# A change to a kernel

A Trainium2 kernel in raw Bass. Each change is traced through the code before it is run; then its result is given, and at the end why.

## The inputs

From the reference program:

~~~python
D_MODEL = 1024
BATCH = 1
SEQ = 1024
DEPTH = 1
DEC_BATCH = 8
DEC_SEQ = 4
PAST_LEN = 4096
PAGE_SIZE = 128
C_CONV = D_MODEL
CONV_WIDTH = 31
N_HEADS = 8
QK_NOPE = 128
QK_ROPE = 64
V_DIM = 128
Q_LORA = 384
KV_LORA = 256
ROPE_THETA = 10000.0
Q_BLOCK = 128
ATTN_SCALE = (QK_NOPE + QK_ROPE) ** -0.5
D_FF = 2816
FFN_CONV_WIDTH = 3
DN_ALPHA = (2.0 * DEPTH) ** 0.25
DN_BETA = (8.0 * DEPTH) ** -0.25
LN_EPS = 1e-5
RMS_EPS = 1e-6
SPLIT_Q = 2 * C_CONV
SPLIT_KV = SPLIT_Q + Q_LORA
SPLIT_KR = SPLIT_KV + KV_LORA
SPLIT_GATE = SPLIT_KR + QK_ROPE
IN_WIDTH = SPLIT_GATE + 2 * D_MODEL
POOL_NUM, POOL_DEN = 5, 4
kernel_name = 'hybrid_conformer_mla_convffn_deepnorm_step'
~~~

The reference program's inputs, by name, type and shape:

~~~text
x_prompt: float32 [1, 1024, 1024]
x_sample: float32 [8, 4, 1024]
cache_kv_latent: float32 [1, 320, 128, 256]
cache_k_rope: float32 [1, 320, 128, 64]
state_conv: float32 [1, 8, 30, 1024]
state_ffn_conv: float32 [1, 8, 2, 5632]
page_table: int32 [8, 32]
w_in: float32 [1, 1024, 4800]
b_in: float32 [1, 4800]
conv_dw_w: float32 [1, 31, 1024]
conv_dw_b: float32 [1, 1024]
conv_ln_g: float32 [1, 1024]
conv_ln_b: float32 [1, 1024]
w_conv_out: float32 [1, 1024, 1024]
q_norm_g: float32 [1, 384]
w_uq: float32 [1, 384, 1536]
kv_norm_g: float32 [1, 256]
w_uk: float32 [1, 256, 8, 128]
w_uv: float32 [1, 256, 8, 128]
w_mla_out: float32 [1, 1024, 1024]
w_mix_out: float32 [1, 1024, 1024]
ln1_g: float32 [1, 1024]
ln1_b: float32 [1, 1024]
w_up: float32 [1, 1024, 5632]
ffn_dw_w: float32 [1, 3, 5632]
ffn_dw_b: float32 [1, 5632]
w_down: float32 [1, 2816, 1024]
ln2_g: float32 [1, 1024]
ln2_b: float32 [1, 1024]
~~~

## The kernel

This version passes the check below. Parts that the changes do not touch are left out, as marked.

~~~python
from contextlib import ExitStack
import numpy as np
import concourse.bass as bass
from concourse import mybir
F32 = mybir.dt.float32
F32R = mybir.dt.float32r
BF16 = mybir.dt.bfloat16
I32 = mybir.dt.int32
ALU = mybir.AluOpType
ACT = mybir.ActivationFunctionType
AX = mybir.AxisListType
P = 128
D = 1024
S = 1024
NB, NT = 8, 4
NS = NB * NT
T = S + NS
CW = 31
FW = 3
H = 8
DN, DR, DV = 128, 64, 128
QL, KL = 384, 256
PAST, PAGE = 4096, 128
# ... lines 24 to 32 left out
NEG = -1.0e30
MT = D // P
CH = T // 3
KT = D // P
FT = F // P
HALO = CW - 1
KEEP = HALO + NS
V_A, V_GL, V_Q, V_KV, V_KR = 0, 8, 16, 19, 21
V_GA, V_GB, V_CB, V_LG, V_LB, V_QG, V_KG, V_FB = 22, 30, 38, 46, 54, 62, 65, 67
# ... lines 42 to 44 left out
def program(nc, A, O):
    ctx = ExitStack()
    with ctx:
        base0 = (nc.sbuf_base + 63) // 64 * 64
        top = nc.sbuf_usable_end
        def at(name, shape, dt, off):
            size = int(np.prod(shape[1:])) * (2 if dt == BF16 else 4)
            assert base0 + off + size <= top, (name, base0 + off + size, top)
            return nc.alloc_sbuf_tensor_at(name, shape, dt, offset=base0 + off)
        def sem(name):
            return ctx.enter_context(nc.semaphore(name))
        ident = at("ident", [P, P], F32, 0)
        maskc = at("maskc", [P, P], F32, 512)
        ones = at("ones", [P, P], F32, 1024)
# ... lines 59 to 64 left out
        RAW, HL = 2, 4
        R0 = 4480
        wraw = at("wraw", [P, RAW, D], F32, R0)
# ... lines 68 to 73 stand in the diff
        u = at("u", [P, MT, T], F32, R1 + 2 * XB)
        sl = at("sl", [P, MT, T], F32R, R1 + 2 * XB)
        sh = at("sh", [P, MT, T], F32R, R1 + 3 * XB)
        Y = R1 + 3 * XB
# ... lines 78 to 84 left out
        Z = R1 + 4 * XB
# ... lines 86 to 95 left out
        psx = [ctx.enter_context(nc.psum_tensor(f"ps{n}", [P, 3, 512], F32)) for n in "ab"]
        pst = ctx.enter_context(nc.psum_tensor("pst", [P, 2, 512], F32))
# ... lines 98 to 116 left out
        rk = at("rk", [P, T], F32, X0 + 63360)
# ... lines 118 to 120 left out
        U0 = X0 + 2 * XB
# ... lines 122 to 130 left out
        knh = at("knh", [P, S], F32R, U0 + 50176)
        knl = at("knl", [P, S], F32R, U0 + 54272)
        vh = at("vh", [P, 8, P], F32R, U0 + 58368)
        vl = at("vl", [P, 8, P], F32R, U0 + 62464)
        pbuf = [at(f"pbuf{j}", [P, S], F32, Z + 16896 + j * 4096) for j in range(2)]
# ... lines 136 to 170 stand in the diff
        mgl = at("mgl", [P, MT, T], F32R, X0 + 3 * XB)
        mt = (stat, s1)
        res = at("res", [P, MT, T], F32, X0)
        frows = at("frows", [NB * (FW - 1), 2 * F], F32, X0 + XB)
        pfx = at("pfx", [P, 2 * FT, NB, FW - 1], F32, Z + 25344)
# ... lines 176 to 250 left out
        pv_done = sem("pv_done")
        o_read = sem("pv_read")
        smp_in = sem("sample_tables_in")
        idx_done = sem("page_rows_known")
# ... lines 255 to 280 stand in the diff
        vl_done = sem("v_lo_done")
        gm_in = [sem(f"gate_b_and_merged_a_in{j}") for j in range(2)]
# ... lines 283 to 314 left out
        y_b = sem("ln2_bias_done")
        y_out = [sem(f"y_out{j}") for j in range(4)]
# ... lines 317 to 328 stand in the diff
            ring[name] = (j, uses[j])
            uses[j] += 1
        U1A = list(uses)
        uses = [uses[0] + 2 * MT, uses[1] + 2 * MT]
        for k, name in enumerate(("kv0", "kv1", "mean", "kr", "q0", "var", "q1", "q2", "ya0", "ya1",
# ... lines 334 to 367 left out
        w_in_v = A["w_in"].rearrange("l (k p) c -> p (l k) c", p=P)
        w_co_v = A["w_conv_out"].rearrange("l (k p) c -> p (l k) c", p=P)
        def slot3(t, n):
            return t[:, n % t.shape[1], :].rearrange("p (k c) -> p k c", c=P)
        def split(x):
# ... lines 373 to 378 stand in the diff
            for t in range(4):
                sp.dma_start(xrow[t][:, :], A["x_prompt"][0, t * P:(t + 1) * P, :]).then_inc(x_in[t], 16)
                if t == 0:
                    sp.dma_start(ident[:, :], A["c_ident"]).then_inc(c_in, 16)
            for t in range(4, 9):
                sp.wait_ge(x_hi, t - 3)
                if t < 8:
                    sp.dma_start(xrow[t % 4][:, :], A["x_prompt"][0, t * P:(t + 1) * P, :]).then_inc(x_in[t % 4], 16)
                else:
                    sp.dma_start(xrow[0][0:NS, :], A["x_sample"].rearrange("b t c -> (b t) c")).then_inc(x_in[0], 16)
            sp.dma_start(maskc[:, :], A["c_mask"]).then_inc(c2_in, 16)
            def load(n, src):
                sp.wait_ge(lo_done, n + 1)
                sp.dma_start(slot3(wraw, n % RAW), src).then_inc(raw_in[n % RAW], 16)
# ... lines 393 to 437 left out
            with sp.Fori(0, H) as h:
                sp.wait_ge(lo_done, 2 * h + (N2 + 1))
                s0, s1_ = slot3(wraw, N2), slot3(wraw, N2 + 1)
                sp.dma_start(s0[:, 0:3, :], uq[:, :, bass.ds(h * HQ, DN)]).then_inc(raw_in[0], 16)
                for c, w, f in kr_parts:
                    sp.dma_start(s0[:, 3:6, c:c + w], uq[:, :, bass.ds(h * HQ + (DN + f), w)]).then_inc(hq_in, 16)
                sp.dma_start(s0[:, 6:8, :], uk[:, :, bass.ds(h * DN, DN)]).then_inc(hq_in, 16)
                sp.wait_ge(lo_done, 2 * h + (N2 + 2))
                sp.dma_start(s1_[:, 0:2, :], uv[:, :, bass.ds(h * DV, DV)]).then_inc(raw_in[1], 16)
# ... lines 447 to 449 left out
            def w_next(n):
# ... lines 451 to 454 left out
                else:
                    c = ((n - N5) // 2) * P + ((n - N5) % 2) * F
                    load(n, w_up_v[:, :, c:c + P])
            def merge_in(m):
                sp.dma_start(tmp[m % 2][:, :], gb_d[m]).then_inc(gm_in[m % 2], 16)
# ... lines 460 to 466 stand in the diff
                sp.wait_ge(stg_out[j], 16 * (MT + 4))
            merge_in(0)
            merge_in(1)
            for m in range(MT):
                w_next(N3 + m + 2)
# ... lines 472 to 476 left out
            sp.dma_start(frows[:, :], A["state_ffn_conv"][0].rearrange("b t c -> (b t) c")).then_inc(fr_in, 16)
# ... lines 478 to 483 left out
            def ffn_load(g, kind):
                n, ns = blk(g, kind)
                sp.wait_ge(lo_done, n + 1)
                if kind in (DOWN0, DOWN1):
                    cols = slice(0, D // 2) if kind == DOWN0 else slice(D // 2, D)
                    rows_ = slice(FT - 2, FT) if g == "last" else bass.ds(g[0] * 4 + 2 * g[1], 2)
                    dst = wraw[:, ns % RAW, :].rearrange("p (k c) -> p k c", k=2)
# ... lines 491 to 508 left out
            for t in range(9):
                n = P if t < 8 else NS
                sp.wait_ge(y_b, t + 1)
                dst = O["y_p"][0, t * P:(t + 1) * P, :] if t < 8 else O["y_s"].rearrange("b t c -> (b t) c")
# ... lines 513 to 522 left out
        def _(act):
# ... lines 524 to 551 left out
            with act.Fori(0, MT // 2) as i:
                for s in range(2):
                    m = 2 * i + s
                    for t in range(4):
# ... lines 556 to 559 left out
                        if t == 0:
# ... lines 561 to 566 left out
                            nc.scalar.activation(split(g_ext[s][:, HALO:]), acc(0), ACT.Identity,
                                                 bias=vec[:, bass.ds(m + V_A, 1)]).then_inc(free[0], 1)
                        elif t == 1:
                            act.wait_ge(w_used, 4 * m + (HL + 2))
                            nc.scalar.activation(split(sg[s][:, :]), acc(1), ACT.Sigmoid,
                                                 bias=vec[:, bass.ds(m + V_GL, 1)]).then_inc(free[1], 1)
                        else:
                            act.wait_ge(w_used, 4 * m + (HL + t + 1))
                            act.wait_ge(stg_out[t % 2], 16 * m + 16)
                            nc.scalar.activation(split(stg[t % 2][:, :]), acc(t), ACT.Sigmoid,
                                                 bias=vec[:, bass.ds(m + (V_GB if t == 2 else V_GA), 1)]
# ... lines 578 to 720 left out
            def act_head(h, s, more):
                for i in range(10):
                    if i < 8:
# ... lines 724 to 726 left out
                        src = psx[i % 2][:, :, :].rearrange("p b n -> p (b n)")[:, 0:n]
                        nc.scalar.activation(pbuf[i % 2][:, 0:n], src, ACT.Exp, bias=nmx[:, i:i + 1],
                                             accum_out=rs[:, i:i + 1]).then_inc(free[i % 2], 1)
# ... lines 730 to 741 left out
                    if i >= 3 and i % 2 == 1:
                        a_ = (i - 3) // 2
                        act.wait_ge(pv_done, 4 * h + (a_ + 2))
                        nc.scalar.activation(vt[:, bass.ds(h, 1), a_ * 2 * P:(a_ + 1) * 2 * P].rearrange("p o n -> p (o n)"),
                                             psx[a_ % 2][:, 2, 0:2 * P], ACT.Copy).then_inc(o_read, 1)
# ... lines 747 to 751 left out
            act.sem_inc(o_read, 2)
            act_project(0, 0)
            act_values(0, 0)
            with act.Fori(0, H // 2 - 1) as i:
                for s in range(2):
                    act_head(2 * i + s, s, True)
            act_head(H - 2, 0, True)
# ... lines 759 to 789 stand in the diff
            act.wait_ge(vs_read, 1)
            for m in range(MT):
                nc.scalar.activation(vth[:, m, :], vt[:, m, :], ACT.Copy).then_inc(vh_done, 1)
            for m in range(MT):
                hi(N3 + m + 2)
# ... lines 795 to 811 left out
            for m in range(MT):
                act.wait_ge(l1_n, m + 1)
                nc.scalar.activation(res[:, m, :], res[:, m, :], ACT.Identity, scale=vec[:, V_L1G + m:V_L1G + m + 1],
                                     bias=vec[:, V_L1B + m:V_L1B + m + 1]).then_inc(l1_x, 1)
# ... lines 816 to 831 left out
            def act_ffn(g):
                for kind in kinds(g):
# ... lines 834 to 849 left out
                    new = ue[v][:, FW - 1 + S:].rearrange("p (b t) -> p b t", t=NT)
# ... lines 851 to 882 left out
        def _(pool):
# ... lines 884 to 889 left out
            def lo(n):
                pool.wait_ge(hi_done, n + 1)
                nc.gpsimd.tensor_tensor(wlo[:, n % HL, :], wraw[:, n % RAW, :], whi[:, n % HL, :].bitcast(F32),
                                        ALU.subtract).then_inc(lo_done, 1)
            with pool.Fori(0, MT) as m:
                for t in range(4):
                    pool.wait_ge(hi_done, 4 * m + (t + 1))
                    nc.gpsimd.tensor_tensor(wlo[:, t, :], wraw[:, t % RAW, :], whi[:, t, :].bitcast(F32),
                                            ALU.subtract).then_inc(lo_done, 1)
# ... lines 899 to 902 left out
            with pool.Fori(0, H // 2) as i:
                for s in range(2):
                    for v, w in ((0, D), (1, 2 * P)):
                        n = N2 + 2 * s + v
                        pool.wait_ge(hi_done, 4 * i + (n + 1))
# ... lines 908 to 934 stand in the diff
                for kind in kinds(g):
                    n, ns = blk(g, kind)
                    pool.wait_ge(hi_done, n + 3)
                    nc.gpsimd.tensor_tensor(wlo[:, (ns + 2) % HL, :], wraw[:, (ns + 2) % RAW, :],
                                            whi[:, (ns + 2) % HL, :].bitcast(F32), ALU.subtract).then_inc(lo_done, 1)
# ... lines 940 to 944 left out
            for t in range(9):
                n = P if t < 8 else NS
                pool.wait_ge(y_g, t + 1)
                nc.gpsimd.tensor_tensor(yrow[t % 4][0:n, :], yrow[t % 4][0:n, :], b2[0:n, :], ALU.add).then_inc(y_b, 1)
        @block.vector
        def _(dve):
            nc.vector.memset(ones[:, :], 1.0).then_inc(ones_set, 1)
            nc.vector.memset(s1[:, :], 0.0)
            dve.sem_inc(free[0], 1)
            dve.sem_inc(free[1], 1)
            dve.sem_inc(conv_done, 2)
            for t in range(9):
                n = P if t < 8 else NS
                src = psx[t % 2][:, 0:2, :].rearrange("p b (k n) -> p (b k) n", n=P)[:, :, 0:n]
# ... lines 959 to 1114 left out
            def dve_head(h, s, more):
                for i in range(9):
# ... lines 1117 to 1124 left out
                    if i < 8:
                        dve.wait_ge(s_done, 8 * h + (i + 1))
                        src = psx[i % 2][:, :, :].rearrange("p b n -> p (b n)")[:, 0:(i + 1) * P]
                        nc.vector.reduce_max(nmx[:, i:i + 1], src, axis=AX.X, negate=True).then_inc(mx_done, 1)
# ... lines 1129 to 1140 left out
                    dve_values(h + 1, 1 - s)
            dve.sem_inc(pt_lo, 2)
            dve.wait_ge(orow_r, 10)
# ... lines 1144 to 1151 stand in the diff
                    dve_head(2 * i + s, s, True)
            dve_head(H - 2, 0, True)
# ... lines 1154 to 1232 stand in the diff
                                        ).then_inc(vl_done, 1)
            def merged_lo(m):
                dve.wait_ge(mh_done, m + 1)
                nc.vector.tensor_tensor(mgl[:, m, :], mt[m % 2][:, :], mgh[:, m, :].bitcast(F32), ALU.subtract
                                        ).then_inc(ml_done, 1)
            for m in range(MT):
                dve.wait_ge(w_used, N3 + m + HL + 1)
# ... lines 1240 to 1246 left out
                nc.vector.tensor_tensor(mt[m % 2][:, :], mt[m % 2][:, :], stg[m % 2][:, :], ALU.add).then_inc(mg_done, 1)
# ... lines 1248 to 1283 left out
            def ffn_conv(g, kind):
# ... lines 1285 to 1288 left out
                bias = vec[:, V_FB + f:V_FB + f + 1] if g == "first" else vec[:, bass.ds(f + V_FB, 1)]
# ... lines 1290 to 1294 left out
                for part_ in range(2):
                    if part_:
                        dve.wait_ge(se_set, 2 * q + (2 if v else 1))
                    for k in range(FW):
                        h = h_s if part_ else h_p
                        src = se[v][:, :, k:k + NT] if part_ else ue[v][:, k:k + S]
# ... lines 1301 to 1386 left out
        def _(pe):
# ... lines 1388 to 1485 left out
            def mm3(out, pairs, first=True, last=True):
                steps = [(w, x) for wh, wl, xh_, xl_ in pairs for w, x in ((wh, xh_), (wh, xl_), (wl, xh_))]
# ... lines 1488 to 1566 left out
            pe.sem_inc(t_done, 3)
            pe.sem_inc(pv_done, 1)
            pe_project(0, 0)
            pe_values(0, 0)
            with pe.Fori(0, H // 2 - 1) as i:
                for s in range(2):
# ... lines 1573 to 1580 stand in the diff
                if r >= 2:
                    pe.wait_ge(ql_r, r - 1)
                for v in range(4):
                    h, k = 2 * r + v // 2, v % 2
                    last = nc.tensor.transpose(pst[:, r % 2, v * P:(v + 1) * P], wukp[:, k, h * DN:(h + 1) * DN], ident[:, :])
# ... lines 1586 to 1590 left out
            for k in range(2):
                for h in range(H):
# ... lines 1593 to 1677 stand in the diff
                                            ol[:, k, :, h * NT:(h + 1) * NT], start=k == 0, stop=k == 1)
            last.then_inc(vs_done, 1)
            for m in range(MT):
                weighed(N3 + m, f"mla{m}", vth, vtl, vl_done if m == 0 else None)
# ... lines 1682 to 1757 left out
def constants():
# ... lines 1759 to 1762 left out
    rope = np.concatenate([cos, cos, -sin, sin], 0)
    mask = np.where(np.arange(P)[None, :] > np.arange(P)[:, None], NEG, 0.0).astype(np.float32)
    new = np.full((NS, NB, H, NT), NEG, np.float32)
    for b in range(NB):
# ... lines 1767 to 1775 stand in the diff
    nc = _bacc.Bacc("TRN2", target_bir_lowering=False, num_devices=1)
    arrays, ins, outs = {}, {}, {}
# ... lines 1778 to 1788 left out
~~~

## The check

Each version is built for the chip and then run in the instruction-level simulator with its race detector on. The run must end, and the outputs must be finite and agree with the reference within bounds. A version can fail by a data race, a semaphore race, a deadlock, NaN or inf, wrong values, a read of memory that it has not written, or a refusal by the build. The simulator fills memory that was never written with NaN and refuses most reads of bytes that still belong to an earlier tile.

## Change 1, to the kernel above

~~~diff
--- before.py
+++ after.py
@@ -68,6 +68,12 @@
         whi = at("whi", [P, HL, D], F32R, R0 + 8192)
         wlo = at("wlo", [P, HL, D], F32R, R0 + 24576)
         R1 = R0 + 40960
+        N1B = 4 * MT
+        N1C = N1B + 6
+        N2 = N1C + MT
+        N3 = N2 + 2 * H
+        N4 = N3 + MT
+        N5 = N4 + MT
         XB = MT * T * 4
         xh = at("xh", [P, MT, T], F32R, R1)
         xl = at("xl", [P, MT, T], F32R, R1 + XB)
@@ -136,35 +142,39 @@
         qsn = at("qsn", [P, H, NS], F32, Z + 25088)
         qsr = at("qsr", [P, H, NS], F32, Z + 26112)
         cnr = at("cnr", [NS, KL], F32, Z + 27136)
-        mnew = at("mnew", [NS, NB, H * NT], F32, Z + 28160)
+        mnew = at("mnew", [H * NT, NB, NS], F32, Z + 28160)
         cnT = at("cnT", [P, 2, NS], F32, Z + 29184)
         krT = at("krT", [DR, NS], F32, Z + 29440)
-        idx = at("idx", [P, NB, 5], I32, Z + 29568)
+        idx = at("idx", [P, NB, 4], I32, Z + 29568)
         ptb = at("ptb", [P, NB], I32, Z + 29728)
-        part = at("part", [P, 5], F32, Z + 29760)
+        part = at("part", [P, 4], F32, Z + 29760)
         nmx = at("nmx", [P, 8], F32, Z + 29792)
         rs = at("rs", [P, 8], F32, Z + 29824)
         rr = at("rr", [P, 8], F32, Z + 29856)
         HT = H * NT
         NTL = PAST // P
         cb = [at(f"cb{j}", [P, NTL, KL], F32, X0 + j * 32768) for j in range(2)]
-        kb = [at(f"kb{j}", [P, NTL, DR], F32, Z + j * 8192) for j in range(2)]
+        A0 = U0 + XB
+        rk2 = [at(f"rk{j}", [P, 512], F32R, A0 + j * 2048) for j in range(2)]
+        px = at("px", [P, NTL, HT], F32, A0 + 4096)
+        kb = at("kb", [P, NTL, DR], F32, A0 + 8192)
+        sc = [at(f"sc{j}", [HT, PAST + NS], F32, A0 + 16384 + j * 16512) for j in range(2)]
+        qc = [at(f"qc{j}", [P, 6, P], F32R, A0 + 49408 + j * 3072) for j in range(2)]
+        qall = at("qall", [P, 3, NB, HT], F32, A0 + 55552)
+        orw = at("orw", [HT, KL], F32, Z + 29888)
+        qcf = [at(f"qcf{j}", [P, 3, HT], F32, Z + 30912 + j * 384) for j in range(2)]
+        mxc = [at(f"mxc{j}", [HT, 9], F32, Z + 31680 + j * 64) for j in range(2)]
+        nms = at("nms", [HT, 2], F32, Z + 31808)
+        rsu = at("rsu", [HT, 2], F32, Z + 31840)
+        ris = at("ris", [HT, 2], F32, Z + 31872)
+        pn = at("pn", [NS, HT], F32, Z + 31904)
+        assert N3 % HL == 2
+        cth = [whi[:, j, :].rearrange("p (k n) -> p k n", k=2) for j in range(2)]
+        ctl = [wlo[:, j, :].rearrange("p (k n) -> p k n", k=2) for j in range(2)]
         wukp = at("wukp", [P, 2, H * DN], F32, X0 + 32768)
-        wukT = at("wukT", [P, H, 2, P], F32, Z + 16384)
+        wukT = at("wukT", [P, H, 2, P], F32, A0 + 16384)
         ol = at("ol", [P, 2, NB, HT], F32, X0 + 65536)
-        ct = [at(f"ct{j}", [P, 8, P], F32, U0 + 33792 + j * 4096) for j in range(2)]
-        rt = at("rt", [P, 4, P], F32, U0 + 41984)
-        px = [at(f"px{j}", [P, NTL, HT], F32, U0 + 44032 + j * 4096) for j in range(2)]
-        wuvp = at("wuvp", [P, 2, H * DV], F32, U0 + 52224)
-        qall = at("qall", [P, 4, NB, HT], F32, U0 + 60416)
-        qcur = [at(f"qcur{j}", [P, 4, HT], F32, U0 + 64512 + j * 512) for j in range(2)]
-        m1 = at("m1", [P, HT], F32, U0 + 65536)
-        bcs = at("bcs", [P, HT], F32, U0 + 65664)
-        rs1 = at("rs1", [P, HT], F32, U0 + 65792)
-        rb = at("rb", [P, HT], F32, U0 + 65920)
-        dg = at("dg", [HT, HT], F32, U0 + 66048)
-        sn = at("sn", [NS, HT], F32, U0 + 66176)
-        mxr = at("mxr", [HT, 1], F32, U0 + 66304)
+        wuvp = at("wuvp", [P, 2, H * DV], F32, A0 + 16384)
         vth = at("vth", [P, MT, T], F32R, X0)
         vtl = at("vtl", [P, MT, T], F32R, X0 + XB)
         mgh = at("mgh", [P, MT, T], F32R, U0)
@@ -255,26 +265,29 @@
         wuk_in = sem("w_uk_in")
         wuv_in = sem("w_uv_in")
         c_in_q = [[sem(f"cache{j}_in{g}") for g in range(4)] for j in range(2)]
-        k_in = [sem(f"cache_rope{j}_in") for j in range(2)]
+        k_in = [sem(f"cache_rope_in{g}") for g in range(4)]
         ql_t = sem("w_uk_transposed")
         ql_r = sem("w_uk_read")
         ql_p = sem("q_latent_done")
         ql_c = sem("q_latent_read")
         qc_done = sem("sample_queries_set")
         ct_done = sem("cache_transposed")
-        ct_c = sem("cache_latent_read")
-        ct_k = sem("cache_rope_read")
+        kr_h = sem("cache_rope_hi_done")
+        kr_l = sem("cache_rope_lo_done")
+        ct_h = sem("cache_latent_hi_done")
+        ct_l = sem("cache_latent_lo_done")
         sc_done = sem("sample_scores_done")
-        new_done = sem("new_scores_done")
-        m1_done = sem("lane_max_done")
-        mt_done = sem("lane_max_transposed")
-        dg_done = sem("max_diagonal")
-        bc_done = sem("max_broadcast")
-        sub_done = sem("scores_shifted")
+        sc_c = sem("sample_scores_copied")
+        mx_c = sem("chunk_max_done")
+        mf_done = sem("sample_max_done")
         ex_done = sem("sample_exp_done")
-        rs_done = sem("lane_sums_done")
-        spv_done = sem("sample_pv_done")
-        ol_done = sem("sample_out_done")
+        nw_done = sem("new_scores_done")
+        nw_read = sem("new_scores_read")
+        spt_done = sem("sample_prob_transposed")
+        spt_e = sem("sample_prob_read")
+        pn_e = sem("new_prob_read")
+        spv_done = sem("sample_pv_steps")
+        or_done = sem("sample_out_scaled")
         vs_done = sem("sample_v_done")
         vs_read = sem("sample_v_read")
         vh_done = sem("v_hi_done")
@@ -317,12 +330,6 @@
         kf_t = sem("ffn_rows_transposed")
         kf_r = sem("ffn_rows_read")
         ffn_out = sem("ffn_state_out")
-        N1B = 4 * MT
-        N1C = N1B + 6
-        N2 = N1C + MT
-        N3 = N2 + 2 * H
-        N4 = N3 + MT
-        N5 = N4 + MT
         uses = [5, 4]
         ring = {}
         def take(name, j):
@@ -373,6 +380,9 @@
             return x.rearrange("p (c n) -> p c n", n=CH)
         gate_cols = (0, D, C_G + D, C_G)
         kr_parts = ((0, 64, 0), (64, 32, 32), (96, 32, 0))
+        def place(j, g):
+            return (j + g + (g >= 2)) % 2
+        W = psx[1][:, 2, :]
         block = ctx.enter_context(nc.Block())
         @block.sync
         def _(sp):
@@ -460,7 +470,7 @@
                 sp.dma_start(stg[m % 2][:, :], ma_d[m]).then_inc(gm_in[m % 2], 16)
             w_next(N3)
             w_next(N3 + 1)
-            sp.wait_ge(spv_done, NB + 2)
+            sp.wait_ge(vs_done, 1)
             sp.wait_ge(ma_out[0], 16 * (MT // 2 + 1))
             sp.wait_ge(ma_out[1], 16 * (MT // 2 + 1))
             for j in range(2):
@@ -759,31 +769,51 @@
             act_head(H - 1, 1, False)
             act.wait_ge(pv_done, 4 * H + 1)
             act.dma_start(wukp[:, :, :], A["w_uk"][0].rearrange("(k p) h n -> p k (h n)", p=P)).then_inc(wuk_in, 16)
-            act.dma_start(wuvp[:, :, :], A["w_uv"][0].rearrange("(k p) h n -> p k (h n)", p=P)).then_inc(wuv_in, 16)
             hi(N3)
             hi(N3 + 1)
             for r in range(4):
                 act.wait_ge(ql_t, r + 1)
                 nc.scalar.activation(wukT[:, 2 * r:2 * r + 2, :, :].rearrange("p h k n -> p (h k n)"),
                                      pst[:, r % 2, :], ACT.Copy).then_inc(ql_r, 1)
-            def act_sample(b, j, first):
+            def evac_hi(b, j, g, first):
+                act.wait_ge(ct_done, 8 * b + (g + 1))
+                if g >= 2 or not first:
+                    act.wait_ge(sc_done, 8 * b + (g - 1))
+                nc.scalar.activation(rk2[g % 2][0:DR, :], psx[0][0:DR, 2, :], ACT.Copy).then_inc(kr_h, 1)
+                nc.scalar.activation(cth[g % 2], psx[place(j, g)][:, 0:2, :], ACT.Copy).then_inc(ct_h, 1)
+            def copy_scores(b, j, g):
+                act.wait_ge(sc_done, 8 * b + (g + 1))
+                nc.scalar.activation(sc[j][:, g * 512:(g + 1) * 512], pst[0:HT, g % 2, :], ACT.Copy).then_inc(sc_c, 1)
+            def act_exp(b, j):
+                act.wait_ge(mf_done, 2 * b + 2)
+                act.wait_ge(sc_c, 8 * b + 8)
+                nc.scalar.activation(sc[j][:, :], sc[j][:, :], ACT.Exp, bias=nms[:, j:j + 1], accum_out=rsu[:, j:j + 1]
+                                     ).then_inc(ex_done, 1)
+            def prob_read(b, x):
+                act.wait_ge(spt_done, b + 1)
+                nc.scalar.activation(px[:, :, :].rearrange("p t q -> p (t q)").rearrange("p (b n) -> p b n", b=2),
+                                     psx[x][:, 0:2, :], ACT.Copy).then_inc(spt_e, 1)
+            def act_sample(b, j, first=False):
                 for g in range(8):
-                    act.wait_ge(ct_done, 8 * b + (g + 1))
-                    act.wait_ge(sc_done, 8 * b + (g + 1))
-                    nc.scalar.activation(ct[g % 2][:, 0:8, :].rearrange("p (b k) n -> p b (k n)", b=2),
-                                         psx[g % 2][:, 0:2, :], ACT.Copy).then_inc(ct_c, 1)
-                    if g == 1 and not first:
-                        act_exp(b - 1, 1 - j)
-            def act_exp(b, j):
-                act.wait_ge(sub_done, 3 * b + 4)
-                nc.scalar.activation(px[j][:, :, :], px[j][:, :, :], ACT.Exp).then_inc(ex_done, 1)
-                nc.scalar.activation(sn[:, :], sn[:, :], ACT.Exp).then_inc(ex_done, 1)
+                    evac_hi(b, j, g, first)
+                    if g == 1:
+                        if not first:
+                            act_exp(b - 1, 1 - j)
+                        copy_scores(b, j, 0)
+                        if not first:
+                            prob_read(b - 1, (j + 2) % 2)
+                    elif g > 1:
+                        copy_scores(b, j, g - 1)
+                copy_scores(b, j, 7)
+            act.wait_ge(ql_p, 1)
             act_sample(0, 0, True)
             with act.Fori(0, NB // 2 - 1) as i:
-                act_sample(2 * i + 1, 1, False)
-                act_sample(2 * i + 2, 0, False)
-            act_sample(NB - 1, 1, False)
+                act_sample(2 * i + 1, 1)
+                act_sample(2 * i + 2, 0)
+            act_sample(NB - 1, 1)
+            act.dma_start(wuvp[:, :, :], A["w_uv"][0].rearrange("(k p) h n -> p k (h n)", p=P)).then_inc(wuv_in, 16)
             act_exp(NB - 1, 1)
+            prob_read(NB - 1, 0)
             act.wait_ge(vs_done, 1)
             nc.scalar.activation(vt[:, :, S:], pst[:, 0, 0:H * NS].rearrange("p (h n) -> p h n", h=H), ACT.Copy
                                  ).then_inc(vs_read, 1)
@@ -908,27 +938,29 @@
                         nc.gpsimd.tensor_tensor(wlo[:, n % HL, 0:w], wraw[:, v, 0:w],
                                                 whi[:, n % HL, 0:w].bitcast(F32), ALU.subtract).then_inc(lo_done, 1)
             kv_rows = A["cache_kv_latent"].rearrange("l g (a r) c -> (l g a) (r c)", r=8)
-            kr_rows = A["cache_k_rope"].rearrange("l g (a r) c -> (l g a) (r c)", r=32)
-            def gather(b, j):
-                pool.indirect_dma_start(kb[j][:, :, :].rearrange("p t c -> p (t c)"), None, kr_rows,
-                                        bass.IndirectOffsetOnAxis(ap=idx[:, b, 4:5], axis=0)
-                                        ).then_inc(k_in[j], 16)
-                for g in range(4):
-                    pool.indirect_dma_start(cb[j][:, 8 * g:8 * g + 8, :].rearrange("p t c -> p (t c)"), None, kv_rows,
-                                            bass.IndirectOffsetOnAxis(ap=idx[:, b, g:g + 1], axis=0)
-                                            ).then_inc(c_in_q[j][g], 16)
-            pool.wait_ge(idx_done, 5)
+            kr_rows = A["cache_k_rope"].rearrange("l g (a r) c -> (l g a) (r c)", r=8)
+            def gather(b, g):
+                pool.indirect_dma_start(kb[:, 8 * g:8 * g + 8, :].rearrange("p t c -> p (t c)"), None, kr_rows,
+                                        bass.IndirectOffsetOnAxis(ap=idx[:, b, g:g + 1], axis=0)).then_inc(k_in[g], 16)
+                if b >= 2:
+                    pool.wait_ge(spv_done, 6 * (b - 2) + (2, 3, 4, 6)[g])
+                pool.indirect_dma_start(cb[b % 2][:, 8 * g:8 * g + 8, :].rearrange("p t c -> p (t c)"), None, kv_rows,
+                                        bass.IndirectOffsetOnAxis(ap=idx[:, b, g:g + 1], axis=0)
+                                        ).then_inc(c_in_q[b % 2][g], 16)
+            pool.wait_ge(idx_done, 4)
             pool.wait_ge(s_done, 8 * H)
+            pool.wait_ge(pv_done, 4 * H + 1)
             pool.wait_ge(orow_out[0], 32 * 5)
             pool.wait_ge(orow_out[1], 32 * 4)
+            for g in range(4):
+                gather(0, g)
             lo(N3)
             lo(N3 + 1)
-            gather(0, 0)
             pool.wait_ge(ql_t, 4)
-            gather(1, 1)
-            for b in range(2, NB):
-                pool.wait_ge(spv_done, b + 1)
-                gather(b, b % 2)
+            for b in range(1, NB):
+                for g in range(4):
+                    pool.wait_ge(ct_done, 8 * (b - 1) + 2 * g + 2)
+                    gather(b, g)
             for n in range(N3 + 2, N5 + 2):
                 lo(n)
             def pool_ffn(g):
@@ -1144,8 +1176,8 @@
             dve_project(0, 0)
             dve_values(0, 0)
             dve.wait_ge(smp_in, 16 * 3)
-            for g in range(5):
-                nc.vector.tensor_scalar(idx[:, :, g], ptb[:, :], 16.0 if g < 4 else 4.0, part[:, g:g + 1],
+            for g in range(4):
+                nc.vector.tensor_scalar(idx[:, :, g], ptb[:, :], 16.0, part[:, g:g + 1],
                                         ALU.mult, ALU.add).then_inc(idx_done, 1)
             with dve.Fori(0, H // 2 - 1) as i:
                 for s in range(2):
@@ -1154,79 +1186,81 @@
             dve_head(H - 1, 1, False)
             dve.wait_ge(pv_done, 4 * H + 1)
             hbt = lambda x: x.rearrange("p (h b t) -> p b h t", h=H, b=NB)
-            for r in range(2):
-                rows_ = slice(r * DR, (r + 1) * DR)
-                nc.vector.memset(qall[rows_, 3 - r, :, :], 0.0)
-                nc.vector.tensor_copy(qall[rows_, 2 + r, :, :].rearrange("p b (h t) -> p b h t", h=H),
-                                      qsr[rows_, :, :].rearrange("p h n -> p (h n)").rearrange(
-                                          "p (h b t) -> p b h t", h=H, b=NB)).then_inc(ql_c, 1)
+            nc.vector.tensor_copy(qall[:, 2, :, :].rearrange("p b (h t) -> p b h t", h=H),
+                                  hbt(qsr[:, :, :].rearrange("p h n -> p (h n)"))).then_inc(ql_c, 1)
+            for j in range(2):
+                nc.vector.tensor_scalar(qc[j][:, :, HT:], ident[:, HT:].unsqueeze(1).to_broadcast([P, 6, P - HT]), 0.0,
+                                        None, ALU.mult).then_inc(qc_done, 1)
             dve.wait_ge(ql_p, 1)
             for k in range(2):
                 nc.vector.tensor_copy(qall[:, k, :, :].rearrange("p b (h t) -> p b h t", h=H),
                                       hbt(psx[0][:, 0, k * H * NS:(k + 1) * H * NS])).then_inc(ql_c, 1)
-            tq = lambda x: x.rearrange("p b n -> p (b n)").rearrange("p (t q) -> p t q", q=HT)
-            W = psx[1][:, 2, :]
-            def rope_evac(b, g):
-                dve.wait_ge(ct_done, 8 * b + (2 * g + 1))
-                dve.wait_ge(sc_done, 8 * b + (2 * g + 2))
-                nc.vector.tensor_copy(rt[:, :, :], psx[0][:, 2, :].rearrange("p (k n) -> p k n", n=P)).then_inc(ct_k, 1)
-            def lane_max(b):
-                dve.wait_ge(sc_done, 8 * b + 10)
-                nc.vector.reduce_max(m1[:, :], tq(pst[:, :, :]).rearrange("p t q -> p q t"), axis=AX.X).then_inc(m1_done, 1)
-                dve.wait_ge(new_done, b + 1)
-                nc.vector.tensor_tensor(sn[:, :], W[0:NS, 256:256 + HT],
-                                        mnew[:, bass.ds(b, 1), :].rearrange("p o n -> p (o n)"), ALU.add).then_inc(m1_done, 1)
-                dve.wait_ge(m1_done, 3 * b + 2)
-                nc.vector.tensor_tensor(m1[0:NS, :], m1[0:NS, :], sn[:, :], ALU.max).then_inc(m1_done, 1)
-            def shift(b, j):
-                dve.wait_ge(mt_done, b + 1)
-                nc.vector.reduce_max(mxr[:, :], W[0:HT, 288:416], axis=AX.X).then_inc(dg_done, 1)
-                dve.wait_ge(dg_done, 2 * b + 1)
-                nc.vector.tensor_scalar(dg[:, :], ident[0:HT, 0:HT], mxr[:, 0:1], None, ALU.mult).then_inc(dg_done, 1)
-                dve.wait_ge(bc_done, b + 1)
-                nc.vector.tensor_copy(bcs[:, :], W[:, 0:HT]).then_inc(sub_done, 1)
-                dve.wait_ge(sub_done, 3 * b + 2)
-                dve.wait_ge(spv_done, b + 1)
-                nc.vector.tensor_tensor(px[j][:, :, :], tq(pst[:, :, :]),
-                                        bcs[:, :].unsqueeze(1).to_broadcast([P, NTL, HT]), ALU.subtract
-                                        ).then_inc(sub_done, 1)
-                nc.vector.tensor_tensor(sn[:, :], sn[:, :], bcs[0:NS, :], ALU.subtract).then_inc(sub_done, 1)
-            def lane_sums(b, j):
-                dve.wait_ge(ex_done, 2 * b + 2)
-                nc.vector.reduce_sum(rs1[:, :], px[j][:, :, :].rearrange("p t q -> p q t"), axis=AX.X).then_inc(rs_done, 1)
-                dve.wait_ge(rs_done, 2 * b + 1)
-                nc.vector.tensor_tensor(rs1[0:NS, :], rs1[0:NS, :], sn[:, :], ALU.add).then_inc(rs_done, 1)
-            def normalise(b):
-                dve.wait_ge(spv_done, b + 3)
-                nc.vector.reciprocal(rb[:, :], W[:, 32:32 + HT]).then_inc(ol_done, 1)
-                dve.wait_ge(ol_done, 2 * b + 2)
-                nc.vector.tensor_tensor(ol[:, :, bass.ds(b, 1), :].rearrange("p k o n -> p k (o n)"),
-                                        W[:, 64:64 + 2 * HT].rearrange("p (k n) -> p k n", k=2),
-                                        rb[:, :].unsqueeze(1).to_broadcast([P, 2, HT]), ALU.mult).then_inc(ol_done, 1)
-            def dve_sample(b, j, first):
-                nc.vector.tensor_copy(qcur[j][:, :, :], qall[:, :, bass.ds(b, 1), :].rearrange("p k o n -> p k (o n)")
-                                      ).then_inc(qc_done, 1)
-                rope_evac(b, 0)
+            def queries(b, j):
+                src = qall[:, :, bass.ds(b, 1), :].rearrange("p k o n -> p k (o n)")
+                nc.vector.tensor_copy(qc[j][:, 0:3, 0:HT], src).then_inc(qc_done, 1)
+                dve.wait_ge(qc_done, 3 * b + 3)
+                nc.vector.tensor_tensor(qc[j][:, 3:6, 0:HT], src, qc[j][:, 0:3, 0:HT].bitcast(F32), ALU.subtract
+                                        ).then_inc(qc_done, 1)
+                nc.vector.tensor_copy(qcf[j][:, :, :], src).then_inc(qc_done, 1)
+            def out_read(b):
+                nc.vector.tensor_copy(ol[:, :, bass.ds(b, 1), :].rearrange("p k o n -> p k (o n)"),
+                                      W[:, 320:320 + 2 * HT].rearrange("p (k n) -> p k n", k=2))
+            def evac_lo(j, b, g):
+                dve.wait_ge(kr_h, 8 * b + (g + 1))
+                nc.vector.tensor_tensor(rk2[g % 2][DR:P, :], psx[0][0:DR, 2, :], rk2[g % 2][0:DR, :].bitcast(F32),
+                                        ALU.subtract).then_inc(kr_l, 1)
+                dve.wait_ge(ct_h, 8 * b + (g + 1))
+                nc.vector.tensor_tensor(ctl[g % 2], psx[place(j, g)][:, 0:2, :], cth[g % 2].bitcast(F32),
+                                        ALU.subtract).then_inc(ct_l, 1)
+            def chunk_max(b, j, g):
+                dve.wait_ge(sc_done, 8 * b + (g + 1))
+                nc.vector.reduce_max(mxc[j][:, g:g + 1], pst[0:HT, g % 2, :], axis=AX.X).then_inc(mx_c, 1)
+            def scale_out(b, j):
+                dve.wait_ge(spv_done, 6 * b + 6)
+                nc.vector.tensor_scalar(orw[:, :], W[0:HT, 0:KL], ris[:, j:j + 1], None, ALU.mult).then_inc(or_done, 1)
+            def inverse_sum(b, j):
+                dve.wait_ge(spt_done, b + 1)
+                nc.vector.reciprocal(ris[:, j:j + 1], rsu[:, j:j + 1])
+                nc.vector.tensor_copy(pn[:, :], W[0:NS, 288:288 + HT]).then_inc(pn_e, 1)
+            def dve_sample(b, j, first=False, second=False, last=False):
+                dve.wait_ge(nw_done, b + 1)
+                if not (first or second):
+                    out_read(b - 2)
+                nc.vector.tensor_tensor(sc[j][:, PAST:], W[0:HT, 256:256 + NS],
+                                        mnew[:, bass.ds(b, 1), :].rearrange("p o n -> p (o n)"), ALU.add
+                                        ).then_inc(nw_read, 1)
+                for g in range(8):
+                    evac_lo(j, b, g)
+                    if g:
+                        chunk_max(b, j, g - 1)
+                    if g == 1 and not first:
+                        inverse_sum(b - 1, 1 - j)
+                if not last:
+                    queries(b + 1, 1 - j)
+                chunk_max(b, j, 7)
+                dve.wait_ge(nw_read, b + 1)
+                nc.vector.reduce_max(mxc[j][:, 8:9], sc[j][:, PAST:], axis=AX.X).then_inc(mf_done, 1)
+                dve.wait_ge(mf_done, 2 * b + 1)
+                dve.wait_ge(mx_c, 8 * b + 8)
+                nc.vector.reduce_max(nms[:, j:j + 1], mxc[j][:, :], axis=AX.X, negate=True).then_inc(mf_done, 1)
                 if not first:
-                    shift(b - 1, 1 - j)
-                rope_evac(b, 1)
-                if not first:
-                    lane_sums(b - 1, 1 - j)
-                    normalise(b - 1)
-                rope_evac(b, 2)
-                rope_evac(b, 3)
-                lane_max(b)
-            dve.sem_inc(sub_done, 1)
-            dve.sem_inc(ol_done, 1)
-            dve.wait_ge(ql_c, 4)
-            dve_sample(0, 0, True)
-            with dve.Fori(0, NB // 2 - 1) as i:
-                dve_sample(2 * i + 1, 1, False)
-                dve_sample(2 * i + 2, 0, False)
-            dve_sample(NB - 1, 1, False)
-            shift(NB - 1, 1)
-            lane_sums(NB - 1, 1)
-            normalise(NB - 1)
+                    scale_out(b - 1, 1 - j)
+            dve.wait_ge(ql_c, 3)
+            queries(0, 0)
+            dve_sample(0, 0, first=True)
+            dve_sample(1, 1, second=True)
+            with dve.Fori(1, NB // 2 - 1) as i:
+                dve_sample(2 * i, 0)
+                dve_sample(2 * i + 1, 1)
+            dve_sample(NB - 2, 0)
+            dve_sample(NB - 1, 1, last=True)
+            dve.wait_ge(nw_done, NB + 1)
+            out_read(NB - 2)
+            inverse_sum(NB - 1, 1)
+            scale_out(NB - 1, 1)
+            dve.wait_ge(nw_done, NB + 2)
+            nc.vector.tensor_copy(ol[:, :, NB - 1, :], W[:, 320:320 + 2 * HT].rearrange("p (k n) -> p k n", k=2)
+                                  ).then_inc(nw_read, 1)
             for m in range(MT):
                 dve.wait_ge(vh_done, m + 1)
                 nc.vector.tensor_tensor(vtl[:, m, :], vt[:, m, :], vth[:, m, :].bitcast(F32), ALU.subtract
@@ -1573,8 +1607,6 @@
                     pe_head(2 * i + s, s, True)
             pe_head(H - 2, 0, True)
             pe_head(H - 1, 1, False)
-            pe.sem_inc(sc_done, 2)
-            pe.sem_inc(spv_done, 2)
             pe.wait_ge(wuk_in, 16)
             pe.wait_ge(pt_lo, 12 * H + 2)
             for r in range(4):
@@ -1593,85 +1625,94 @@
                     last = nc.tensor.matmul(psx[0][:, 0, (k * H + h) * NS:(k * H + h + 1) * NS], wukT[:, h, k, :],
                                             qsn[:, h, :], start=True, stop=True)
             last.then_inc(ql_p, 1)
-            pe.wait_ge(ql_c, 4)
-            W = psx[1][:, 2, :]
-            def turn(b, j, g):
+            pe.wait_ge(ql_c, 3)
+            def head(b, j, new=True, out=True):
+                if out:
+                    pe.wait_ge(or_done, b - 1)
+                    for k in range(2):
+                        last = nc.tensor.transpose(W[:, 320 + k * HT:320 + (k + 1) * HT], orw[:, k * P:(k + 1) * P],
+                                                   ident[0:HT, 0:HT])
+                if new:
+                    pe.wait_ge(qc_done, 3 * b + 5)
+                    dst = W[0:HT, 256:256 + NS]
+                    for k in range(2):
+                        nc.tensor.matmul(dst, qcf[j][:, k, :], cnT[:, k, :], start=k == 0, stop=False)
+                    last = nc.tensor.matmul(dst, qcf[j][0:DR, 2, :], krT[:, :], start=False, stop=True)
+                last.then_inc(nw_done, 1)
+            def turn(b, j, g, first, half):
                 if g % 2 == 0:
-                    pe.wait_ge(c_in_q[j][g // 2], (b // 2) * 16 + 16 if isinstance(b, int) else half(b, j) * 16 + 16)
-                if g == 0:
-                    pe.wait_ge(k_in[j], (b // 2) * 16 + 16 if isinstance(b, int) else half(b, j) * 16 + 16)
-                dst = psx[g % 2]
-                for v in range(4 if g % 2 == 0 else 0):
-                    nc.tensor.transpose(psx[0][:, 2, v * P:(v + 1) * P],
-                                        kb[j][:, 4 * g + 2 * v:4 * g + 2 * v + 2, :].rearrange("p t c -> p (t c)"),
-                                        ident[:, :])
+                    pe.wait_ge(c_in_q[j][g // 2], 16 * half + 16)
+                    pe.wait_ge(k_in[g // 2], 16 * b + 16)
+                if g == 3 and not first:
+                    pe.wait_ge(spt_e, b)
+                elif g >= 2 or not first:
+                    pe.wait_ge(ct_l, 8 * b + (-1, 0, 2, 1, 3, 4, 5, 6)[g])
+                dst = psx[place(j, g)]
                 for v in range(4):
                     for k in range(2):
-                        last = nc.tensor.transpose(dst[:, k, v * P:(v + 1) * P],
-                                                   cb[j][:, 4 * g + v, k * P:(k + 1) * P], ident[:, :])
+                        nc.tensor.transpose(dst[:, k, v * P:(v + 1) * P], cb[j][:, 4 * g + v, k * P:(k + 1) * P], ident[:, :])
+                if g or not first:
+                    pe.wait_ge(kr_l, 8 * b + g)
+                for v in range(4):
+                    last = nc.tensor.transpose(psx[0][0:DR, 2, v * P:(v + 1) * P], kb[:, 4 * g + v, :], ident[:, :])
                 last.then_inc(ct_done, 1)
-            def scores(b, j, g):
-                pe.wait_ge(ct_c, 8 * b + (g + 1))
-                pe.wait_ge(ct_k, 4 * b + (g // 2 + 1))
-                if g == 0:
-                    pe.wait_ge(qc_done, b + 1)
-                for v in range(4):
-                    t = 4 * g + v
-                    out = pst[:, t // 16, (t % 16) * HT:(t % 16 + 1) * HT]
-                    for k in range(2):
-                        nc.tensor.matmul(out, ct[g % 2][:, 4 * k + v, :], qcur[j][:, k, :],
-                                         start=k == 0, stop=False)
-                    last = nc.tensor.matmul(out, rt[:, 2 * (g % 2) + v // 2, :], qcur[j][:, 2 + v % 2, :],
-                                            start=False, stop=True)
+            def scores(b, j, g, first):
+                pe.wait_ge(kr_l, 8 * b + (g + 1))
+                pe.wait_ge(ct_l, 8 * b + (g + 1))
+                if g >= 2 or not first:
+                    pe.wait_ge(sc_c, 8 * b + (g - 1))
+                    pe.wait_ge(mx_c, 8 * b + (g - 1))
+                out = pst[:, g % 2, :]
+                q = qc[j]
+                steps = [(q[:, k, :], cth[g % 2][:, k, :]) for k in range(2)]
+                steps += [(q[:, k, :], ctl[g % 2][:, k, :]) for k in range(2)]
+                steps += [(q[:, 3 + k, :], cth[g % 2][:, k, :]) for k in range(2)]
+                steps += [(q[:, 2, :], rk2[g % 2][:, :]), (q[:, 5, :], rk2[g % 2][:, :])]
+                for k, (w, x) in enumerate(steps):
+                    last = nc.tensor.matmul(out, w, x, start=k == 0, stop=k == len(steps) - 1)
                 last.then_inc(sc_done, 1)
-            def new_scores(b, j):
-                pe.wait_ge(ol_done, 2 * b + 1)
-                out = W[0:NS, 256:256 + HT]
-                for k in range(2):
-                    nc.tensor.matmul(out, cnT[:, k, :], qcur[j][:, k, :], start=k == 0, stop=False)
-                nc.tensor.matmul(out, krT[:, :], qcur[j][0:DR, 2, :], start=False, stop=True
-                                 ).then_inc(new_done, 1)
-            def maxima(b):
-                pe.wait_ge(m1_done, 3 * b + 3)
-                nc.tensor.transpose(W[0:HT, 288:416], m1[:, :], ident[:, :]).then_inc(mt_done, 1)
-                pe.wait_ge(dg_done, 2 * b + 2)
-                nc.tensor.matmul(W[:, 0:HT], ones[0:HT, :], dg[:, :], start=True, stop=True).then_inc(bc_done, 1)
-            def values(b, j):
-                pe.wait_ge(rs_done, 2 * b + 2)
-                nc.tensor.matmul(W[:, 32:32 + HT], ones[:, :], rs1[:, :], start=True, stop=True)
-                for k in range(2):
-                    out = W[:, 64 + k * HT:64 + (k + 1) * HT]
-                    for t in range(NTL):
-                        nc.tensor.matmul(out, cb[j][:, t, k * P:(k + 1) * P], px[j][:, t, :], start=t == 0, stop=False)
-                    last = nc.tensor.matmul(out, cnr[:, k * P:(k + 1) * P], sn[:, :], start=False, stop=True)
+            def prob_turn(b, j, x):
+                pe.wait_ge(ex_done, b + 1)
+                for t in range(NTL):
+                    nc.tensor.transpose(psx[x][:, t // 16, (t % 16) * HT:(t % 16 + 1) * HT], sc[j][:, t * P:(t + 1) * P],
+                                        ident[0:HT, 0:HT])
+                nc.tensor.transpose(W[0:NS, 288:288 + HT], sc[j][:, PAST:], ident[0:HT, 0:HT]).then_inc(spt_done, 1)
+            def values(b, j, v):
+                if v == 0:
+                    pe.wait_ge(spt_e, b + 1)
+                    pe.wait_ge(pn_e, b + 1)
+                for t in range(6 * v, min(6 * v + 6, NTL + 1)):
+                    w, x = (px[:, t, :], cb[j][:, t, :]) if t < NTL else (pn[:, :], cnr[:, :])
+                    last = nc.tensor.matmul(W[0:HT, 0:KL], w, x, start=t == 0, stop=t == NTL)
                 last.then_inc(spv_done, 1)
-            def pe_sample(b, j, first):
-                turn(b, j, 0)
-                turn(b, j, 1)
-                if not first:
-                    maxima(b - 1)
-                    pe.wait_ge(sub_done, 3 * (b - 1) + 3)
+            def pe_sample(b, j, half, first=False, second=False):
+                head(b, j, out=not (first or second))
+                turn(b, j, 0, first, half)
+                turn(b, j, 1, first, half)
                 for g in range(8):
-                    scores(b, j, g)
+                    scores(b, j, g, first)
+                    if g == 0 and not first:
+                        pe.wait_ge(ct_l, 8 * b + 1)
+                        pe.wait_ge(nw_read, b + 1)
+                        prob_turn(b - 1, 1 - j, j)
+                    if g >= 2 and not first:
+                        values(b - 1, 1 - j, g - 2)
                     if g + 2 < 8:
-                        turn(b, j, g + 2)
-                    if g == 1 and not first:
-                        values(b - 1, 1 - j)
-                new_scores(b, j)
-            half_of = {}
-            def half(b, j):
-                return half_of[j]
-            pe_sample(0, 0, True)
-            with pe.Fori(0, NB // 2 - 1) as i:
-                half_of[1], half_of[0] = i, i + 1
-                pe_sample(2 * i + 1, 1, False)
-                pe_sample(2 * i + 2, 0, False)
-            pe_sample(NB - 1, 1, False)
-            maxima(NB - 1)
-            values(NB - 1, 1)
+                        turn(b, j, g + 2, first, half)
+            pe.wait_ge(qc_done, 5)
+            pe_sample(0, 0, 0, first=True)
+            pe_sample(1, 1, 0, second=True)
+            with pe.Fori(1, NB // 2) as i:
+                pe_sample(2 * i, 0, i)
+                pe_sample(2 * i + 1, 1, i)
+            head(NB, 0, new=False)
+            pe.wait_ge(ct_l, 8 * NB)
+            prob_turn(NB - 1, 1, 0)
+            for v in range(6):
+                values(NB - 1, 1, v)
+            head(NB + 1, 1, new=False)
             pe.wait_ge(wuv_in, 16)
-            pe.wait_ge(ol_done, 2 * NB + 1)
-            pe.wait_ge(sub_done, 3 * NB + 1)
+            pe.wait_ge(nw_read, NB + 1)
             for h in range(H):
                 for k in range(2):
                     last = nc.tensor.matmul(pst[:, 0, h * NS:(h + 1) * NS], wuvp[:, k, h * DV:(h + 1) * DV],
@@ -1767,9 +1808,9 @@
         for t in range(NT):
             new[b * NT:b * NT + t + 1, b, :, t] = 0.0
     a = np.arange(P)[:, None] % 4
-    part = np.concatenate([4 * a + np.arange(4)[None, :], a], 1)
+    part = 4 * a + np.arange(4)[None, :]
     return {"c_ident": np.eye(P, dtype=np.float32), "c_mask": mask, "c_rope": rope,
-            "c_new": new.reshape(NS, NB, H * NT), "c_part": part.astype(np.float32)}
+            "c_new": np.ascontiguousarray(new.reshape(NS, NB, H * NT).T), "c_part": part.astype(np.float32)}
 def kernel(**inputs):
     import concourse.bacc as _bacc
     from concourse.bass_utils import run_bass_kernel_spmd as _run
~~~

### Trace

1. The diff, in order.
- Ring constants: moved upward, values unchanged.
- Buffers: `mnew` becomes [32, 8, 32]. `idx` and `part` lose a column. `kb` becomes single. `sc`, `qc`, `rk2`, `px`, `qall`, `wukT` and `wuvp` sit from A0 = U0+XB. Small tiles sit up to Z+32032. `cth`/`ctl` alias slots 0 and 1 of `whi`/`wlo`.
- Semaphores: four `k_in`, plus new `kr_*`, `ct_*`, `sc_c`, `mx_c`, `mf_done`, `nw_*`, `spt_*`, `pn_e`, `or_done`.
- SP: waits `vs_done` instead of `spv_done`.
- ACT: hi evacuation, score copies, exp with sum, probability copy. The `wuvp` load moves later.
- Pool: gathers by quarter.
- DVE: queries, lo evacuation, chunk maxima, scaling.
- PE: queries become stationary; adds `head`, `prob_turn` and six `values` steps.
- Host: `c_new` is transposed and `part` is [P, 4].

2. Space. XB = 33792. `rk2` is A0+0..4096, `px` to 8192, `kb` to 16384, `sc` 2×16512 to 49408, `qc` 2×3072 to 55552, `qall` to 58624. If X0 = R1, as the layout suggests (the line is left out), A0+58624 = Z+24832, below `qsn` at Z+25088. `pn` ends at Z+32032, which is 180608+32032 = 212640 from base0. About 212,800 bytes are usable, leaving about 200 bytes. `sbuf_base` and the exact `top` are not printed, so this stays a small open risk.

3. Overlays. Does `wukT` (A0+16384..24576) collide with `sc[0]`? ACT writes `sc[0]` only after `act.wait_ge(ql_p, 1)`. DVE's `PAST:` columns start at A0+32768. `wuvp` lands on `sc[0]` after `act_sample(NB-1, 1)`, whose `prob_read(6)` waited `spt_done` 7, so PE has read it. N3 = 32+6+8+16 = 62 and 62 % 4 = 2, so N3 and N3+1 take slots 2 and 3 and leave 0 and 1 for `cth`/`ctl`. `hi(N3+2)` follows `vs_read`.

4. Operands. `evac_lo` takes one PSUM and one SBUF input, starting at partition 0, and writes from partition 64, a quadrant start. Rope contraction: rows 0-63 of `rk2` are hi and rows 64-127 are lo. `qall[:, 2]` takes all 128 rows of `qsr`, whose two halves the old code used for the two packed tiles, so q·(hi+lo) results. `qc` columns 32..127 are `ident`×0, finite, so 128 output rows are written. `cth` is [P,2,512], fitting one bank per matmul. New scores are [128,32]ᵀ·[128,32] into W[0:32,256:288], and `mnew` transposed is (HT, NB, NS), which matches.

5. Transpose banks. `place(0,·)` = 0,1,1,0,1,0,1,0 and `place(1,·)` is its complement. Turn 2 reuses chunk 1's pair and waits 8b+2. Turns 4 to 7 wait 3, 4, 5, 6, the chunks two back. Turn 0 of b uses psx[j], last holding chunk 6 of b-1, and waits 8b-1. Turn 1 waits 8b. Turn 3 follows `prob_turn` in psx[j] and waits `spt_e` b. For the first sample it waits `ct_l` 1. `ct_l` also covers ACT's read, since DVE waited `ct_h`. The rope bank waits `kr_l` 8b+g, the previous chunk. All match.

6. Operand reuse. `evac_hi` waits `sc_done` 8b+g-1, meaning chunk g-2 has been read. DVE writes the lower half of `rk2` and `ctl` after `kr_h`/`ct_h`, so it inherits that wait. Score bank g%2 waits `sc_c` and `mx_c` 8b+g-1, also chunk g-2.

7. Gathers. Quarter g of `kb` waits `ct_done` 8(b-1)+2g+2, the two chunks just transposed. `cb` for b=2 waits `spv_done` 2, 3, 4, 6. Steps cover tiles 0-5, 6-11, 12-17, 18-23, 24-29, 30-32, so tiles 0-7, 8-15, 16-23 and 24-31 are free in turn. Each DMA semaphore has been waited to its old value before its next increment. `cb[1]` covers `wukp`, and `ql_t` 4 precedes it. Index: page·16 + 4a+g at eight rows gives row 32a+8g for both caches.

8. W, a shared bank. `head(1)` waits `qc_done` 8, after DVE's read of new scores 0. `head(2)` waits `or_done` 1, given by `scale_out(0)`, the last W read of sample 1. `prob_turn` waits `nw_read` b+1, which covers `out_read` too. `values` waits `pn_e`, and `scale_out` waits 6b+6. The accumulation over six steps has no other start in W between them, which matters because a start clears bits for the whole bank.

9. The tail of W. After `head(NB, ..)` PE waits only `ct_l` 64 and `ex_done` 8, then writes W[0:32,288:320], while `out_read(6)` reads W[:,320:384]. No increment orders the pair. The bytes are disjoint, but the Trainium skill's PSUM page says that a collision goes by bank and quadrant. In time, 32 transposes into psx[0] come first and `out_read` is one copy of 64 columns, so overlap is unlikely. The step leaves a possible bank conflict, not a byte race.

10. pst read by two engines. `copy_scores` and `chunk_max` both start on `sc_done` 8b+g+1 and read pst[0:32, g%2]. For g = 7 nothing orders them. The same page counts a ScalarE read against a VectorE read of one bank and quadrant as a collision on the chip. Neither writes, so it is no data race by bytes. Whether the simulator reports read against read, no printed line shows. This is the second open point.

11. Queries and softmax. `qc_done` starts at 2, the lo step waits 3b+3, and PE needs 3b+5. Sample 0 gives 3 and 5. `mf_done` 2b+1 and 2b+2 match, and `act_exp` waits 2b+2 and `sc_c` 8b+8. `rsu` is read after `spt_done`, which follows `ex_done`. `px` and `pn` are rewritten after `spt_done` b+1, behind the previous `values`. `orw` is rewritten behind `nw_done`.

12. Progress for b=1. ACT: evac 0, evac 1, exp(0), copy 0, prob_read(0). PE: head, turns 0 and 1, scores 0, prob_turn(0), turn 2, scores 1, turn 3, and so on. DVE: evac 0, evac 1, chunk_max 0, inverse_sum(0), evac 2. prob_turn needs `ct_l` 9 and exp(0), both earlier; turn 2 needs `ct_l` 10; turn 3 needs prob_read(0). No cycle. Tail: `or_done` 7, `nw_done` 9, `spt_done` 8, `spv_done` 48, `or_done` 8, `nw_done` 10, `nw_read` 9, `vs_done` 1. All are reached. Pool's gathers of b depend only on PE work of b-1.

13. Final bytes. `ol` gets samples 0 to 5 in `dve_sample`, 6 in the tail and 7 with `nw_read` 9, which PE awaits. Early regions under `qc` at Z+15616 depend on left-out lines; DVE's `pv_done` wait precedes those writes.

14. Weighing. Counts, shapes and arithmetic close. Open are the two same-bank accesses (steps 9 and 10) and the unprinted space limit. The riskiest new access is the reuse of psx[j] by `prob_turn`, closed by `pe.wait_ge(spt_e, b)` and `ct_l` 8b+1. The forecast is a pass, with a PSUM bank conflict as the likeliest alternative.

Verdict before the run: it passes the check (chance of passing: 66 in 100).

### Result

The version failed with a data race.

~~~text
PsumBankConflict: PSUM bank conflict (core 0): Activation READ(pst) and the earlier DVE READ(pst) both use PSUM bank 6, partitions 0-31, and nothing orders them: the earlier instruction is DVE instruction #1010 and engine Activation is only synchronized with DVE instructions through #1007.
Prior Instruction I-4432 : DVE TensorReduce wait:S[sample_scores_done]>=1 out=[dt.float32@mxc0_148_set:[[9, 32], [1, 1]]] in=[dt.float32@pst_set:[[1024, 32], [1, 512]]] op=AluOpType.max axis=AxisListType.X  update:S[chunk_max_done]++1
Current Instruction I-1688 : ACT Activation wait:S[sample_scores_done]>=1 out=[dt.float32@sc0_140_set:[[4128, 32], [1, 512]]] in=[dt.float32@pst_set:[[1024, 32], [1, 512]], 0, 1, 0] func=ActivationFunctionType.Copy  update:S[sample_scores_copied]++1
~~~

## Trying a fix

Step 10 found it: `chunk_max` (DVE #1010) and `copy_scores` both start on `sc_done` 1 and read bank 6, partitions 0-31; Activation knows DVE only through #1007. The copy must wait for `mx_c`. Step 9's unordered `out_read` and `prob_turn` are mended too.

~~~diff
--- before.py
+++ after.py
@@ -784,4 +784,5 @@
             def copy_scores(b, j, g):
                 act.wait_ge(sc_done, 8 * b + (g + 1))
+                act.wait_ge(mx_c, 8 * b + (g + 1))
                 nc.scalar.activation(sc[j][:, g * 512:(g + 1) * 512], pst[0:HT, g % 2, :], ACT.Copy).then_inc(sc_c, 1)
             def act_exp(b, j):
@@ -1204,5 +1205,5 @@
                 nc.vector.tensor_copy(qcf[j][:, :, :], src).then_inc(qc_done, 1)
             def out_read(b):
-                nc.vector.tensor_copy(ol[:, :, bass.ds(b, 1), :].rearrange("p k o n -> p k (o n)"),
+                return nc.vector.tensor_copy(ol[:, :, bass.ds(b, 1), :].rearrange("p k o n -> p k (o n)"),
                                       W[:, 320:320 + 2 * HT].rearrange("p (k n) -> p k n", k=2))
             def evac_lo(j, b, g):
@@ -1256,5 +1257,5 @@
             dve_sample(NB - 1, 1, last=True)
             dve.wait_ge(nw_done, NB + 1)
-            out_read(NB - 2)
+            out_read(NB - 2).then_inc(nw_read, 1)
             inverse_sum(NB - 1, 1)
             scale_out(NB - 1, 1)
@@ -1708,4 +1709,5 @@
             head(NB, 0, new=False)
             pe.wait_ge(ct_l, 8 * NB)
+            pe.wait_ge(nw_read, NB + 1)
             prob_turn(NB - 1, 1, 0)
             for v in range(6):
@@ -1713,5 +1715,5 @@
             head(NB + 1, 1, new=False)
             pe.wait_ge(wuv_in, 16)
-            pe.wait_ge(nw_read, NB + 1)
+            pe.wait_ge(nw_read, NB + 2)
             for h in range(H):
                 for k in range(2):
~~~

Each score copy now follows the maximum of its chunk. No cycle results: `chunk_max` of chunk g-1 needs `evac_hi` of chunk g, which ACT issues before that copy, and chunk 7 needs no later copy. In the tail `out_read(6)` raises `nw_read` to 9 before `prob_turn`, and the last copy raises it to 10. The remaining risk is a conflict or an overlay in left-out lines that the first stop hid; a pass is likelier. Chance of passing: 77 in 100.

The patched version passed the check.

The run confirms that the patched version passes the check; it was not run on a chip. The patch cures the reported pair by one wait in `copy_scores`. It gives up the freedom to start a chunk's copy before its maximum is done, and undoes no part of the change. The tail edits on `nw_read` were not tested alone, so the run does not prove them necessary. The rule asks only that the two reads be ordered, so "must" in the text before this run is too strong: a wait for `sc_c` in `chunk_max` would order the pair as well.

## Why change 1 failed

The Trainium skill's PSUM page decides the case: two engines may not use one bank and quadrant at once, reads against reads included. It measured ScalarE-read with VectorE-read raising `PSUM_COLLISION`, status 1004, and mostly wrong data. On a chip the kernel would be exposed to that error and to wrong data when the reads overlap.

Before the change, the sample scores in `pst` were read by DVE alone.

The trace in hindsight. Step 10 found the exact pair and cited the rule, then weakened it: "Neither writes, so it is no data race by bytes." The rule goes by bank, partitions and order, so bytes and writes were the wrong test. Step 10 also stressed g = 7, although the pair is unordered from g = 0: `evac_lo` orders DVE behind ACT's `ct_h` for chunk g, and ACT's next copy, of chunk g-1, carries no DVE wait.

Step 9 found a second real gap: `out_read(6)` against the last `prob_turn`, both in `W`. It discounted that by saying "overlap is unlikely", but a guess about time is no order. The message does not name this pair, and no run shown here tells whether the check would report it. The patched version lacks the gap, since PE waits for that `out_read` before the transposes.

Step 14 named a bank conflict as the likeliest alternative, yet called the reuse of `psx[j]`, which its waits close, the riskiest access. It should have ranked step 10 first, as certain to be unordered.

To carry over. When a change lets two of TensorE, ScalarE and VectorE access one PSUM bank and quadrant, look for an order between the two accesses, by a direct wait or through a chain of waits. Disjoint bytes, two reads or a timing estimate do not close the question.
